# A change to a kernel

A Trainium2 kernel in Tile. Each change is traced through the code before it is run; then its result is given, and at the end why.

## The inputs

From the reference program:

~~~python
D_MODEL = 1024
BATCH = 1
SEQ = 512
DEPTH = 2
CHUNK = 64
N_A_LAYERS = DEPTH // 2
N_B_LAYERS = DEPTH - N_A_LAYERS
HEAD_DIM = 64
N_MIX_HEADS = (3 * D_MODEL // 4) // HEAD_DIM
D_MIX = N_MIX_HEADS * HEAD_DIM
N_MEM_HEADS = 4
D_MEMQ = D_MODEL - D_MIX
N_MEM = 256
LORA_W = 64
LORA_A = 64
LORA_V = 32
LORA_G = 128
LN_X_EPS = 64e-5
RMS_EPS = 1e-6
LEFT_CHUNKS = 8
BAND = (LEFT_CHUNKS + 1) * CHUNK
PAD_LEN = LEFT_CHUNKS * CHUNK
REL_CLIP = 256
REL_TABLE = CHUNK + REL_CLIP
D_FF = 256 * ((8 * D_MODEL // 3 + 255) // 256)
CONV_W = 3
kernel_name = 'hybrid_rwkv7_chunkattn_yoco_mem'
~~~

The reference program's inputs, by name, type and shape:

~~~text
x: float32 [1, 512, 1024]
mem: float32 [1, 256, 1024]
mem_norm: float32 [1024]
ln1: float32 [2, 1024]
ln2: float32 [2, 1024]
w_out: float32 [2, 1024, 1024]
w_mem_kv: float32 [2, 1024, 512]
ffn_in: float32 [2, 1024, 5632]
ffn_conv: float32 [2, 3, 2816]
ffn_conv_b: float32 [2, 2816]
ffn_out: float32 [2, 2816, 1024]
a_w_in: float32 [1, 1024, 2560]
a_mu_rkv: float32 [1, 3, 768]
a_mu_x: float32 [1, 3, 1024]
a_w0: float32 [1, 768]
a_w1: float32 [1, 1024, 64]
a_w2: float32 [1, 64, 768]
a_a0: float32 [1, 768]
a_a1: float32 [1, 1024, 64]
a_a2: float32 [1, 64, 768]
a_g1: float32 [1, 1024, 128]
a_g2: float32 [1, 128, 768]
a_k_k: float32 [1, 768]
a_k_a: float32 [1, 768]
a_r_k: float32 [1, 12, 64]
a_lnx_w: float32 [1, 768]
a_lnx_b: float32 [1, 768]
a_mu_v: float32 [0, 1024]
a_v0: float32 [0, 768]
a_v1: float32 [0, 1024, 32]
a_v2: float32 [0, 32, 768]
ln_kv: float32 [1024]
w_kv: float32 [1024, 1536]
b_w_in: float32 [1, 1024, 1024]
b_rel: float32 [1, 12, 320]
ln_f: float32 [1024]
~~~

## The kernel

This version passes the check below. Parts that the changes do not touch are left out, as marked.

~~~python
import math
from contextlib import ExitStack
import numpy as np
import concourse.bass as bass
import concourse.tile as tile
from concourse import mybir
from concourse._compat import with_exitstack
F32 = mybir.dt.float32
F32R = mybir.dt.float32r
AF = mybir.ActivationFunctionType
ALU = mybir.AluOpType
AX = mybir.AxisListType
I32 = mybir.dt.int32
PSUM = bass.MemoryType.PSUM
P = 128
S = 512
# ... lines 17 to 19 left out
NMEM = 256
# ... lines 21 to 43 left out
_CST = [("ident", 128), ("ones_d", 2), ("blk1", 128), ("blkc", 128), ("hs1", 2), ("hsm", 2),
        ("m1", 128), ("i64", 64), ("x0", 128)]
# ... lines 46 to 51 left out
def _constants():
# ... lines 53 to 58 left out
    same = (i[:, None] // 64) == (i[None, :] // 64)
    put("ident", np.eye(P, dtype=f))
# ... lines 61 to 69 left out
    put("i64", (s == t).astype(f))
# ... lines 71 to 73 left out
def weave(gens, tc=None):
    live = [[g[0], float(g[1]), 0.0, 0.0, g[2] if len(g) > 2 else 0, None] for g in gens]
    now = 0.0
    while live:
# ... lines 78 to 93 left out
        cost, wait = y if isinstance(y, tuple) else (y, 0)
        now += cost
        e[2] += cost
        e[3] = now + wait
W_AT = {"whi": 0, "wlo": 32}
# ... lines 99 to 101 left out
def trunk_kernel(ctx, tc, A, out):
    nc = tc.nc
    PE, V, SC, GP = nc.tensor, nc.vector, nc.scalar, nc.gpsimd
    cp = ctx.enter_context(tc.tile_pool(name="cp", bufs=1))
# ... lines 106 to 108 left out
    def wtile(name, dt=F32R, tag=None, at=None, slot=None):
        if name in turns:
# ... lines 111 to 115 left out
            at = W_AT[name] if at is None else at
        else:
            at = at or 0
        t = wp.tile([P, 1056], dt, name=name, tag=tag or name, bufs=1 if name in turns else 2)
        return t[:, at:at + 1024]
    banks = {}
    def open_banks(stack, **n):
        for k, b in n.items():
            banks[k] = stack.enter_context(tc.tile_pool(name="ps" + k, bufs=b, space=PSUM))
    open_banks(ctx, D=2)
    cst = cp.tile([P, NCST], F32, name="cst")
    vec = cp.tile([P, NVEC + 28], F32, name="vec")[:, :NVEC]
    r1h = cp.tile([P, KD, S], F32R, name="r1h", tag="r1h")
    r1l = cp.tile([P, KD, S], F32R, name="r1l", tag="r1l")
    acc = cp.tile([P, S], F32, name="acc")
    rho = cp.tile([P, S], F32, name="rho")
    rc = cp.tile([P, 12], F32, name="rc")[:, :4]
    def C(name, lo=0, n=None):
        o, w = COFF[name]
        return cst[:, o + lo:o + lo + (w if n is None else n)]
# ... lines 136 to 139 left out
    def ps_s(shape=(P, S)):
        return banks["S"].tile(list(shape), F32, name="pss", tag="pss")
# ... lines 142 to 145 left out
    def ups():
        return ps_s((P, 8, 64))
    def open_tmp(stack, n):
        banks["tmp"] = stack.enter_context(tc.tile_pool(name="ep", bufs=n))
# ... lines 150 to 153 left out
    def split_w(raw, n, src=None, pin=lambda i: i, first=False, hold=False, at=None):
        hi = wtile("whi", at=at)
        lo = wtile("wlo", at=at)
        high = lambda: pin(SC.copy(hi[:, :n], raw))
        def low():
            if src is not None:
                pin(SC.activation(lo[:, :n], raw, AF.Copy, scale=-1.0))
                GP.dma_start(lo[:, :n], src, accum_op=ALU.add)
# ... lines 162 to 169 left out
    def raw_w(src, n=1024):
        raw = wtile("wraw", F32)
        raw_at[0] = nc.sync.dma_start(raw[:, :n], src)
        return raw[:, :n]
    def load_w(src, n=1024, lo=None, at=None):
        return split_w(raw_w(src, n), n, src if (lo_on[0] if lo is None else lo) else None, at=at)
    def mm3(ps, wh, wl, ah, al, start, stop):
        PE.matmul(ps, wh, ah, start=start, stop=False)
        PE.matmul(ps, wh, al, start=False, stop=False)
        PE.matmul(ps, wl, ah, start=False, stop=stop)
# ... lines 180 to 184 left out
    def dense(ps, units, act, order=None, start=True, stop=True):
        ks = [(w, j, k) for w, kk in units for j, k in enumerate(kk)]
        if order is not None:
            ks = [next(q for q in ks if q[2] == k) for k in order]
        for n, ((wh, wl), j, k) in enumerate(ks):
# ... lines 190 to 193 left out
        for n, ((wh, wl), j, k) in enumerate(ks):
            dense_at[0] = PE.matmul(ps, wl[:, j * P:(j + 1) * P], act(k)[0], start=False,
                                    stop=stop and n == len(ks) - 1)
            if n % 2 or n == len(ks) - 1:
# ... lines 198 to 203 left out
    def split_to(h_, l_, src):
        SC.copy(h_, src)
        V.tensor_tensor(l_, src, h_, op=ALU.subtract)
# ... lines 207 to 219 left out
    def rsqrt_steps(pool, a, n):
# ... lines 221 to 223 left out
        for _ in range(3):
# ... lines 225 to 228 left out
    def norm_tile(src, m, gain, h_, l_):
        if gain is not None and m == KD - 1:
            scaled_split(src, m, gain, h_, l_)
        sq = acc if m == 0 else tmp()
        SC.activation(sq[:], src, AF.Square)
        if m:
            V.tensor_tensor(acc[:], acc[:], sq[:], op=ALU.add)
        if gain is not None and m < KD - 1:
            scaled_split(src, m, gain, h_, l_)
    def scaled_split(src, m, gain, h_, l_):
        return (SC.activation(h_[:, m], src, AF.Copy, scale=Vc(gain, m)),
                V.scalar_tensor_tensor(l_[:, m], src, Vc(gain, m), h_[:, m], op0=ALU.mult, op1=ALU.subtract))
    norm_at = [None]
    na, nr = (cp.tile([P, 8], F32, name=n_) for n_ in ("na", "nr"))
    def norm_steps(acc_, rho_, n=4, rc_=None, tied=False, apart=False, into=(None, None), root=None):
        if tied:
            yield 0, 3000
        ps = ps_s()
        with behind_dense() if tied else ExitStack():
            for t in range(n):
                PE.matmul(ps[:, 2 * t:2 * t + 2], acc_[:, t * P:(t + 1) * P], C("ones_d"), start=True, stop=True)
        a = into[0] or cp.tile([P, 8], F32, name="rha", tag="rha")
        V.tensor_scalar(a[:, :n], ps[:, 0:2 * n:2], RMS_EPS, None, op0=ALU.add)
        r = root(cp, a[:, :n], n) if root else rsqrt_small(cp, a[:, :n], n, into[1])
        if rc_ is not None:
            V.tensor_copy(rc_[:, :n], r[:, :n])
        yield n * 220, 4000
        bc = tmp()
        norm_at[0] = V.tensor_copy(bc[:, :n * P].rearrange("p (t c) -> p t c", c=P), r[:, :n].unsqueeze(2).to_broadcast([P, n, P]))
        if apart:
            yield 0
        pt = ps_s()
        for t in range(n):
            PE.transpose(pt[:, t * P:(t + 1) * P], bc[:, t * P:(t + 1) * P], C("ident"))
        SC.copy(rho_, pt[:, :n * P])
# ... lines 264 to 279 stand in the diff
                    qt = q2 * 2 + qq
                    SC.activation(pp_[:, qq * 256:(qq + 1) * 256], ps[:, qq * 256:(qq + 1) * 256], AF.Exp,
                          bias=st[:, qt:qt + 1], accum_out=st[:, 4 + qt:5 + qt])
                V.reciprocal(st[:, 8 + q2 * 2:10 + q2 * 2], st[:, 4 + q2 * 2:6 + q2 * 2])
                for qq in range(2):
                    qt = q2 * 2 + qq
# ... lines 286 to 299 stand in the diff
                for hh in range(2):
                    hs = slice(hh * 64, hh * 64 + 64)
                    PE.matmul(pso[hs, :], vm[l][:, kt, (f * 2 + hh) * 64:(f * 2 + hh + 1) * 64], pts[f, hh, kt],
# ... lines 303 to 320 stand in the diff
            ps = ps_d()
            pre.append((w, ps))
            yield from dense(ps[:], [(w, K8)], act, order=order, stop=False)
    def out_proj(l, act, taken, xT, order, pre=(), done=()):
        for m in range(KD):
            if m < len(pre):
                w, ps = pre[m]
                run(dense(ps[:], [(w, K8)], act, order=[k for k in order if k not in done], start=False))
            else:
                w = load_w(A["w_out"][l, m])
# ... lines 331 to 335 left out
    def ffn(l, hp, U, T, new_x, xT, after=None, tokens=None):
# ... lines 337 to 342 left out
        def prod(ps, w, x, late=False):
            (wh, wl), o, *ol = w
            ol = ol[0] if ol else o
            for ks in ((0, 1, 2), (3,)) if late else (range(4),):
                for k in ks:
                    for n in range(2):
                        PE.matmul(ps, wh[:, o + k * P:o + k * P + P], x[k][n], start=k == n == 0, stop=False)
                for k in ks:
# ... lines 351 to 354 left out
        h1, h2 = slice(0, 256), slice(256, 512)
        G1, S2, G2, V2, S3, S1, V1 = range(7)
        S4 = V1
        class Seven:
# ... lines 359 to 368 left out
            def rest_apart(self):
                self.lows = [tmp(F32R) for _ in range(2)]
                for n, low in enumerate(self.lows):
                    SC.activation(low[:], self.raw[:, G2 + n], AF.Copy, scale=-1.0)
                    GP.dma_start(low[:], self.second[:, n], accum_op=ALU.add)
            def rest(self):
                self.low = wtile("wlv", tag="wraw", at=W_NARROW)
                keep(SC.activation(self.low[:], self.pair(G2), AF.Copy, scale=-1.0))
                GP.dma_start(self.low[:].rearrange("p (a s) -> p a s", a=2), self.second, accum_op=ALU.add)
            def rest1(self):
                self.slot = 1 + self.j % 2
                self.low1 = wtile("wlo", at=W_NARROW, slot=self.slot)
# ... lines 381 to 396 left out
            def high(self, what, n=1024):
                hi = wtile("whi", at=W_NARROW)
                keep(SC.copy(hi[:, :n], self.pair(what) if n > S else self.raw[:, what]))
                return hi
            def lower(self, what, hi, n=1024):
                lo = wtile("wlo", at=W_NARROW, slot={S3: 0, S4: self.slot, G1: self.slot}[what])
# ... lines 403 to 425 left out
            def frame(self, prev2, prev, nxt, norm=None, ending=None):
# ... lines 427 to 429 left out
                f1, f2, f3, self.f4 = (ps_f() for _ in range(4))
# ... lines 431 to 502 left out
        def ending():
            j = NFF - 1
            last7 = made[j - 1]
            src = A["ffn_in"][l, j]
            made[j - 2].end2()
            wg = split_w(raw_w(src[0]), 1024, src[0], keep, True, True)
# ... lines 509 to 521 left out
            wv_raw = raw_w(src[1])
# ... lines 523 to 544 left out
        BLOCK = {"g1": 0, "v1": 1, "g2": 2, "v2": 3}
        def fetch(raw, *names, add=False):
            for name in names:
                src = A["ffn_out7"][l, BLOCK[name]].rearrange("p (k s) -> p k s", k=7)
                for k in range(0, 7, 2):
                    ks = slice(k, min(k + 2, 7))
                    if add:
                        GP.dma_start(raw[:, ks], src[:, ks], accum_op=ALU.add)
                    else:
                        nc.sync.dma_start(raw[:, ks], src[:, ks])
# ... lines 555 to 557 left out
        def two_parts(hl, src, pin=lambda i: i):
# ... lines 559 to 573 left out
        def rows(pss, act, k0, ch, first, last):
            hi, lo, n = ch
            for t, ps in pss:
                ts = slice(t * P, t * P + P)
                for i in range(n):
                    for a in act:
                        PE.matmul(ps[:], a[:, k0 + i, ts], hi[:, i * S:i * S + S],
                                  start=bool(first) and (first is True or t in first) and a is act[0] and i == 0, stop=False)
            for t, ps in pss:
                ts = slice(t * P, t * P + P)
                for i in range(n):
                    PE.matmul(ps[:], act[0][:, k0 + i, ts], lo[:, i * S:i * S + S], start=False, stop=bool(last) and t in last and i == n - 1)
        def seventh(pss, raw, act, first=True, last=True, read=None, side=()):
            pss, side = list(enumerate(pss)), iter(side)
# ... lines 588 to 598 left out
        def plain(pss, half, cs, new, ends=(), order=(0, 1, 2, 3), side=(), at=None):
# ... lines 600 to 607 left out
        def out_by_seven():
# ... lines 609 to 613 left out
            two = range(2)
# ... lines 615 to 622 left out
            at = []
# ... lines 624 to 664 left out
            turn = lambda th, mh, t: lambda _: after.turn(th, mh, blk, (t,))
# ... lines 666 to 688 left out
            plain(pe + pc, 1, range(4), (0, 1, 2, 3), (2, 3), (2, 3, 0, 1), side(1, 1) if tokens else [id, *side(1, 0), lambda _: after.post((0, 1, 2, 3), slice(0, S))])
            for t in two:
                closed(1, t, 1, pc[t])
            if tokens:
                tokens.out(1, two, blk)
            def read(t):
# ... lines 695 to 697 left out
                else:
                    if t:
                        after.meanwhile()
                    after.turn(0, 1, blk, (t,))
            seventh(pe, rs, operand(sl), first=False, read=read,
                    side=() if tokens else [id, after.load, *side(1, 1), lambda _: after.post((4, 5, 6, 7), h2)])
# ... lines 704 to 758 left out
    top, bot = slice(0, 64), slice(64, 128)
    HS = (top, bot)
    actx = ExitStack()
    open_banks(actx, S=4, L=2)
    open_tmp(actx, 6)
    lp = actx.enter_context(tc.tile_pool(name="lp", bufs=1))
    kmT0 = lp.tile([P, 2, NMEM], F32, name="kmT0")
# ... lines 766 to 782 left out
    def kt_(name, shape=(P, S), bufs=None, dt=F32):
        if bufs is None:
            return kp.tile(list(shape), dt, name=name, tag=name)
        return kp.tile(list(shape), dt, name=name, tag=name, bufs=bufs)
# ... lines 787 to 795 left out
    xs = [Tt3[:, 0:2].rearrange("p m c t -> p m (c t)"),
          kt_("MQ", (P, 8, 128))[:].rearrange("p a b -> p (a b)").rearrange("p (m s) -> p m s", m=2)]
    xs += [flat(kt_("AR", (P, NCH, 2, 64), bufs=2), 2) for _ in range(2)]
    lraw = wtile("wraw", F32)
    for m in range(KD):
        nc.sync.dma_start(xs[m // 2][:, m % 2], A["xT"][:, m])
        if m in (0, 2):
            u = slice(m * 256, m * 256 + 512)
# ... lines 804 to 811 left out
    for _ in range(6):
# ... lines 813 to 817 left out
    mh, ml = (flat(kt_("ML", (P, 2, NCH, 192), bufs=2), 12)[:, 0:8].bitcast(F32R) for _ in range(2))
    macc = kt_("W", (P, 8, 64))[:].rearrange("p c t -> p (c t)")
    mrc = lp.tile([P, 4], F32, name="mrc")
    def lora_split(idx, raw, parts=1):
        hi, lo = zip(*((wtile("whi"), wtile("wlo"))
                       for _ in range(2)))
        held.update((n_, (turns[n_] + 1 + i_) % 3) for n_ in turns for i_ in range(2))
        mraw = flat(kt_("KB", (P, NCH, 3, 64), bufs=2), 1)[:, 0, 0:1024]
# ... lines 826 to 828 left out
        for k in range(0, 8, n):
            s = slice(k * P, (k + n) * P)
# ... lines 831 to 846 left out
    with tc.issue_after(last_x[0].ins), tc.issue_after(last_x[1].ins):
# ... lines 848 to 854 left out
        V.tensor_copy(blk1[:], C("blk1"))
# ... lines 856 to 864 left out
        for X in Xs:
            V.tensor_copy(X[:, :, 0], C("x0").rearrange("p (m i) -> p m i", i=16)[:, :, 0])
    for t_ in Tts:
        for h in range(2):
            GP.memset(t_[h * 64 + 32:h * 64 + 64, :, 0:32], 0.0)
    def lora_pair(idx, w, wm):
        pa, pb = ps_l(), ps_l()
        two = dense(pa[:], [(w, K8)], hact), dense(pb[:], [(wm, K8)], hact)
        for n in (0, 0, 1, 1) + (0, 1) * 6 + (0,) * 4 + (1,) * 4 if idx == 0 else (0,) * 12 + (1,) * 12:
            yield next(two[n])
# ... lines 875 to 890 left out
    def mem_kv():
        norm = norm_steps(macc[:, :NMEM], macc[:, NMEM:], 2, mrc, True, False, (None, None), rsqrt_steps)
        yield next(norm)
        yield next(norm)[0]
        for l in range(2):
            km, vm_ = (kmT0, vm0) if l == 0 else (tmp(F32, (P, 2, 256)) for _ in range(2))
            for f in range(2):
                w = load_w(A["w_memk"][l, f])
                ps = ps_l()
                yield from dense(ps[:, :NMEM], [(w, K8)], pair_of(mh, ml))
                yield from norm
                V.tensor_tensor(km[:, f], ps[:, :NMEM], macc[:, NMEM:], op=ALU.mult)
            ps = [ps_l(), ps_l()]
            for u in range(2):
                wh, wl = load_w(A["w_memv"][l, u])
                for j in range(4):
                    k = u * 4 + j
                    for t in range(2):
                        ws = slice(j * 256, (j + 1) * 256)
                        ts = slice(t * P, (t + 1) * P)
                        pt = ps[t][:, :256]
                        PE.matmul(pt, mh[:, k, ts], wh[:, ws], start=k == 0, stop=False)
                        PE.matmul(pt, ml[:, k, ts], wh[:, ws], start=False, stop=False)
                        PE.matmul(pt, mh[:, k, ts], wl[:, ws], start=False, stop=k == 7)
                    yield 650
            for t in range(2):
                SC.activation(vm_[:, t], ps[t][:, :256], AF.Copy, scale=mrc[:, t:t + 1])
            if l:
                nc.sync.dma_start(kv1[0], km)
                nc.sync.dma_start(kv1[1], vm_)
    MEMKV_COST = 2 * (16 * 648 + 8 * 650) + 600
# ... lines 922 to 927 stand in the diff
            for t in range(4):
                PE.matmul(ps[:, 2 * t:2 * t + 2], sq[:, t * P:(t + 1) * P], C(sel), start=True, stop=True)
        a = kt_("hra", (P, 8), bufs=2)
        fix(a[:], ps[:, 0:8])
        r = rsqrt_steps(kp, a[:], 8)
        yield 700, 3000
        bc = tmp()
        V.tensor_copy(bc[:].rearrange("p (g c) -> p g c", c=64), r[:].unsqueeze(2).to_broadcast([P, 8, 64]))
        pt = bank()
        for t in range(4):
            PE.transpose(pt[:, t * P:(t + 1) * P], bc[:, t * P:(t + 1) * P], C("ident"))
        yield pt
    rsc = lp.tile([P, 3], F32, name="rsc")
    for n_, v_ in enumerate((RS_B / 2, RS_D / 2, LN_X_EPS)):
        GP.memset(rsc[:, n_:n_ + 1], v_)
    def head_wide(src, fix, bank, tied=False):
        sq, hi, lo = tmp(), tmp(F32R), tmp(F32R)
        SC.activation(sq[:], src, AF.Square)
        split_to(hi[:], lo[:], sq[:])
        ps = bank()
# ... lines 948 to 961 left out
    U = [(c, h, HS[h], HS[1 - h]) for c in range(NCH) for h in range(2)]
    MC = 16 * 80
    d2s = [dp.tile([2, 8, 2, 4, NCH, 32], F32, name="d2" + "ab"[n_], tag="d2" + "ab"[n_]) for n_ in range(2)]
    def prepare(i, T):
# ... lines 966 to 968 left out
        wa = kt_("wa", (P, 2, P))
        for h in range(2):
            nc.sync.dma_start(wa[HS[h]], A["wa2"][i].rearrange("p (a f) -> p a f", a=2))
        wah = kt_("wah", (P, 2, P), dt=F32R)
        wal = kt_("wal", (P, 2, P), dt=F32R)
        split_to(wah[:], wal[:], wa[:])
        pz = ps_s()
        pa = ps_s()
# ... lines 977 to 984 left out
        th = kt_("a")
        SC.activation(th[:], pa[:], AF.Tanh, scale=0.5, bias=aw0h[:, i:i + 1])
        def proj(j, nm, nxt):
# ... lines 988 to 991 left out
            yield from dense(ps[:], [(w, K8)], hact)
            p_ = tmp()
            V.tensor_tensor(p_[:], ps[:], rho[:], op=ALU.mult)
            d = kt_("v", bufs=2) if nm == "v" else kt_("krv", bufs=2)
# ... lines 996 to 998 left out
        dE = kt_("dE", (P, NCH), bufs=3)
        Ei = kt_("Ei")
        KB = kt_("KB", (P, NCH, 3, 64), bufs=2)
        AR = kt_("AR", (P, NCH, 2, 64), bufs=2)
        Tt = Tts[i % 3]
        bon = kt_("bon", bufs=3)
        kn = kt_("kn")
        kh = kt_("kh")
# ... lines 1007 to 1013 left out
        def keys():
            k = T["k"]
            SC.activation(kn[:], k[:], AF.Copy, scale=kneg[:, i:i + 1])
            if i in WIDE_K:
                hr = head_wide(kn[:], lambda o, p: V.tensor_scalar(o, p, 1e-24, None, op0=ALU.max), ps_s, i < NPAIR - 1)
            else:
                sq = tmp()
                SC.activation(sq[:], kn[:], AF.Square)
                hr = head_rsqrt(sq, "hs1", lambda o, p: V.tensor_scalar(o, p, 1e-24, None, op0=ALU.max), ps_s, i < NPAIR - 1)
# ... lines 1023 to 1037 left out
            Lc = kt_("Lc", (P, NCH, 32), bufs=2)
            d1 = dp.tile([2, 4, NCH, 16, 16], F32, name="d1", tag="d1", bufs=2)
            for u in range(4):
                rw = slice(u * 32, u * 32 + 32)
# ... lines 1042 to 1045 left out
            T["scores"] = pe, SC.copy(KB[:, :, 2, :], KB[:, :, 0, :])
            Lr = kt_("Lr", (P, 16, 16))
# ... lines 1048 to 1051 left out
            X, X0 = Xs[i % 2], C("x0").rearrange("p (m i) -> p m i", i=16)
            for q in range(15):
                k, n = q // 2 + 1, 15 - q
                L1 = Lr[:, q + 1:, q:q + 1]
                if q == 0:
                    u = kt_("Xu", (P, 120))
# ... lines 1058 to 1067 left out
                u = kt_("Xu", (P, 120))
# ... lines 1069 to 1078 left out
            Tc = kt_("Tc", (P, NCH, 32))
# ... lines 1080 to 1083 left out
        def bonus():
# ... lines 1085 to 1091 left out
            pb = ps_s()
# ... lines 1093 to 1098 left out
        at = {1: decay(), n0: kk, n0 + 3: kk, n0 + 6: kk, n0 + 8: bo}
        for n, y in enumerate(chain(proj(1, "k", 0), proj(0, "r", 2), proj(2, "v", None))):
            yield y
            if n + 1 in at:
                y = next(at[n + 1])
# ... lines 1104 to 1110 left out
    def front(i, T, nxt=None):
        v, KB, AR, Tt, Lc, Tc = c3(T["v"][:]), T["KB"], T["AR"], T["Tt"], T["Lc"], T["Tc"]
        ML = kt_("ML", (P, 2, NCH, 192), bufs=2)
        for c4 in range(2):
            ps = [ps_s((P, 4, 128)) for _ in range(2)]
            for c in range(4):
                cc = c4 * 4 + c
                for h in range(2):
                    PE.matmul(ps[h][:, c], KB[HS[h], cc, 1 - h:3 - h].rearrange("p s t -> p (s t)"),
                              AR[HS[h], cc].rearrange("p s t -> p (s t)"), start=True, stop=True)
            for h in range(2):
                V.tensor_tensor(ML[:, h, c4 * 4:c4 * 4 + 4, 0:128], ps[h][:],
                                C("m1").unsqueeze(1).to_broadcast([P, 4, 128]), op=ALU.mult)
            yield 1000
        Rq = kt_("Rq", (P, 8, 64), bufs=2)
        SC.copy(Rq[:], AR[:, :, 1, :])
        VT = kt_("VT", (P, 3, NCH, 64), bufs=2)
        def rows_kb():
            ps = [ups(), ups()]
            for c in range(8):
                for h in range(2):
                    PE.transpose(ps[h][:, c], KB[HS[h], c, 1 - h:3 - h].rearrange("p s t -> p (s t)"),
                                 cst[HS[h], I64:I64 + 64])
            for h in range(2):
                SC.copy(ML[:, h, :, 128:192], ps[h][:])
        def rows_av():
            ps = [ups(), ups()]
            for c in range(8):
                for h in range(2):
                    PE.matmul(ps[h][HS[h], c], AR[HS[h], c, 0], cst[HS[h], I64:I64 + 64], start=True, stop=True)
                for h in range(2):
                    PE.matmul(ps[h][HS[1 - h], c], v[HS[h], c], C("blkc", h * 64, 64)[HS[h]], start=True, stop=True)
# ... lines 1143 to 1148 left out
        if nxt is not None:
            yield lambda: "scores" in nxt
        else:
            yield 0, 9000
        def tied():
            order = ExitStack()
            for ins in (dense_at[0],) if nxt is None else (nxt["keys"], *nxt["scores"]):
                order.enter_context(tc.issue_after(ins.ins))
            return order
        Tn = kt_("Tn", (P, NCH, 32))
# ... lines 1159 to 1162 left out
        ps = ps_s((P, 8, 16))
        for c2 in range(0, 8, 2):
            with tied():
                for c in (c2, c2 + 1):
                    for u in range(4):
                        rw = slice(u * 32, u * 32 + 32)
# ... lines 1169 to 1172 left out
        Y = kt_("Y", (P, NCH, 16))
        with tied():
            SC.copy(Y[:], ps[:])
            for u in range(4):
                rw = slice(u * 32, u * 32 + 32)
# ... lines 1178 to 1181 left out
        ps = ps_s((P, 8, 16))
        for c in range(8):
            for u in range(4):
                rw = slice(u * 32, u * 32 + 16)
# ... lines 1186 to 1188 left out
        for u in range(4):
            rw = slice(u * 32, u * 32 + 16)
# ... lines 1191 to 1194 left out
    def own_tiles():
        return (kt_("W", (P, 8, 64)), kt_("MQ", (P, 8, 128)), kt_("X", (P, 8, 32)), kt_("Tl", (P, NCH, 32)),
                kt_("g2h", (P, P), dt=F32R), kt_("g2l", (P, P), dt=F32R), ps_l)
    def other_tiles():
        ar = kt_("AR", (P, NCH, 2, 64), bufs=2)[:].rearrange("p c s t -> p (c s t)")
        part = lambda o, n: ar[:, o:o + 8 * n].rearrange("p (c t) -> p c t", c=8)
        mq = kt_("KB", (P, NCH, 3, 64), bufs=2)[:].rearrange("p c s t -> p (c s t)")[:, 0:1024]
        mq = mq.rearrange("p (c t) -> p c t", c=8)
        g = kt_("Lr", (P, 2, P), dt=F32R)
        return part(0, 64), mq, part(512, 32), part(768, 32), g[:, 0], g[:, 1], ps_d
    def back(i, T, dst, tiles=own_tiles, go=None):
        Rq, dE, bon, ML, VT, Tt = (T[n] for n in ("Rq", "dE", "bon", "ML", "VT", "Tt"))
        W, MQ, X5, Tl, g2h, g2l, bank = tiles()
        for lo in (slice(0, 32), slice(64, 96)):
            V.transpose(Tl[lo], Tt[lo, :, 0:32])
        ps = ups()
        for c, h, ap, vp in U:
            lo, hi_ = slice(h * 64, h * 64 + 32), slice(h * 64 + 32, h * 64 + 64)
            PE.matmul(ps[hi_, c, 0:32], ML[lo, h, c, 32:64], Tl[lo, c], start=True, stop=True,
                      tile_position=(h * 64, h * 64 + 32))
        for h in range(2):
            hi_ = slice(h * 64 + 32, h * 64 + 64)
            SC.copy(X5[hi_], ps[hi_, :, 0:32])
        yield 650
        ps = ups()
# ... lines 1220 to 1223 left out
        ps = ups()
        for c, h, ap, vp in U:
            lo, hi_ = slice(h * 64, h * 64 + 32), slice(h * 64 + 32, h * 64 + 64)
            PE.matmul(ps[lo, c, 0:32], X5[hi_, c], Tt[hi_, c, 32:64], start=True, stop=True,
                      tile_position=(h * 64 + 32, h * 64))
        for h in range(2):
            lo = slice(h * 64, h * 64 + 32)
            SC.copy(Tt[lo, :, 32:64], ps[lo, :, 0:32])
        yield 650, 400
        for c4 in (slice(0, 4), slice(4, 8)):
            ps = ps_s((P, 4, 2, 64))
            for c in range(c4.start, c4.stop):
                for h in range(2):
                    PE.matmul(ps[HS[h], c % 4], Tt[HS[h], c], VT[HS[h], h:3:2 - h, c], start=True, stop=True)
            SC.copy(W[:, c4], ps[:, :, 0])
            for h in range(2):
                SC.copy(VT[HS[h], h, c4], ps[HS[h], :, 1])
# ... lines 1241 to 1243 left out
        for c4 in (slice(0, 4), slice(4, 8)):
            ps = ps_s((P, 4, 128))
            for c in range(c4.start, c4.stop):
                for h in range(2):
                    PE.matmul(ps[HS[h], c % 4], W[HS[h], c], ML[HS[h], h, c, 64:192], start=True, stop=True)
            V.tensor_tensor(MQ[:, c4, 64:128], ps[:, :, 64:128], C("i64").unsqueeze(1).to_broadcast([P, 4, 64]), op=ALU.add)
# ... lines 1250 to 1261 left out
        for c in range(8):
            for h in range(2):
                PE.matmul(psy[HS[h], c], VT[:, h, c], ML[:, h, c, 64:128], start=c == 0, stop=False)
        yield 1700
        for c in range(8):
            if 0 < c < 7:
                for h in range(2):
                    PE.matmul(psc[HS[h], c], MQ[HS[h], c, 64:128], St[HS[h], c], start=True, stop=True)
                V.scalar_tensor_tensor(St[:, c + 1], psc[:, c], dE[:, c:c + 1], G[:, c], op0=ALU.mult, op1=ALU.add)
                yield 150
            if c:
                for h in range(2):
                    PE.matmul(psy[HS[h], c], St[HS[h], c], MQ[HS[h], c, 0:64], start=False, stop=c == 7)
# ... lines 1275 to 1278 left out
        if i in WIDE_Y:
            hr = head_wide(yc[:], lambda o, p: SC.activation(o, p, AF.Identity, scale=1 / 64, bias=rsc[:, 2:3]), ps_s)
# ... lines 1281 to 1286 left out
        if i not in WIDE_Y:
            hr = head_rsqrt(sq, "hsm", lambda o, p: V.tensor_scalar(o, p, LN_X_EPS, None, op0=ALU.add), ps_s)
# ... lines 1289 to 1297 left out
        dst(i, yc, pg)
# ... lines 1299 to 1307 left out
    def q_mem(src, act, qm):
        for f in range(2):
            w = load_w(src(f))
            ps = ps_d()
            yield from dense(ps[:], [(w, K8)], act)
            V.scalar_tensor_tensor(qm[f], ps[:], 0.125, rho[:], op0=ALU.mult, op1=ALU.mult)
    def dst_mem(f, pso):
        SC.copy(r1h[:, 6 + f], pso[:])
        V.tensor_tensor(r1l[:, 6 + f], pso[:], r1h[:, 6 + f], op=ALU.subtract)
    def flush_mix():
        for m in range(4):
            t_ = tmp()
            with tc.issue_after(Ts[NPAIR - 1]["sent"].ins):
                nc.sync.dma_start(t_[:], mixd[m])
            split_to(r1h[:, m], r1l[:, m], t_[:])
            yield 1
    def chain(*gs_):
        for g in gs_:
            yield from g
    def lora_one():
        with tc.issue_after(norm_at[0].ins):
            *_, lw_ = lora_split(1, lora_load(1))
        yield from lora_pair(1, *lw_)
        held.clear()
    lora0 = lora_pair(0, *lw)
    for _ in range(20):
        next(lora0)
    Ts = [{} for _ in range(NPAIR)]
# ... lines 1336 to 1342 left out
    for _ in range(5):
        next(first)
    memT = [flat(kt_("AR", (P, NCH, 2, 64), bufs=2), 4) for _ in range(2)]
    for u in range(2):
        nc.sync.dma_start(memT[u], A["memT"][:, 4 * u:4 * u + 4])
    with tc.issue_after(norm_at[0].ins):
        for m in range(KD):
            sq = macc[:, :NMEM] if m == 0 else tmp()[:, :NMEM]
            SC.activation(sq, memT[m // 4][:, m % 4], AF.Square)
            if m:
                V.tensor_tensor(macc[:, :NMEM], macc[:, :NMEM], sq, op=ALU.add)
        for m in range(KD):
            src = memT[m // 4][:, m % 4]
            SC.activation(mh[:, m], src, AF.Copy, scale=Vc("mem_norm", m))
            V.scalar_tensor_tensor(ml[:, m], src, Vc("mem_norm", m), mh[:, m], op0=ALU.mult, op1=ALU.subtract)
# ... lines 1358 to 1361 left out
    weave([(first, .981 * PREP_COST), (chain(lora_one(), mem_kv()), 16 * 648 + MEMKV_COST)])
    act1 = hact
    pre = []
    lo_on[0] = 1
    for st_ in range(NPAIR - 1):
        gens = [(front(st_, Ts[st_], Ts[st_ + 1]), 1.069 * FRONT_COST), (prepare(st_ + 1, Ts[st_ + 1]), .971 * PREP_COST)]
        if st_ > 0:
            gens.insert(0, (back(st_ - 1, Ts[st_ - 1], dst_mix), 1.003 * BACK_COST))
        weave(gens, tc)
    qmA = [kt_("kn")[:], kt_("kh")[:]]
# ... lines 1372 to 1380 stand in the diff
        yield 0, ns
    def told(g, n):
        yield from g
        over.add(n)
    def ahead():
        yield lambda: "mem" in over and "state" in Ts[NPAIR - 1]
        yield from out_ahead(0, act1, AHEAD, 2, pre)
    AHEAD = [0, 1, 2, 3, 4, 6, 7]
    a_, b_ = NPAIR - 2, NPAIR - 1
    weave([(told(back(a_, Ts[a_], dst_mix), "back"), 1.5 * BACK_COST),
# ... lines 1391 to 1397 stand in the diff
    mid = ctx.enter_context(tc.tile_pool(name="mid", bufs=1))
    xT = mid.tile([P, KD, S], F32, name="xT")
    def new_r(i, r, dt):
        return (cp, mid)[r - 1].tile([P, KD, S], dt, name=f"r{r}" + "hl"[i], tag=f"r{r}" + "hl"[i])
    r2h, r2l = (new_r(i, 2, F32R) for i in range(2))
    for m in range(0, KD, 2):
        nc.sync.dma_start(xT[:, m:m + 2], A["xT"][:, m:m + 2])
    act2 = pair_of(r2h, r2l)
    fctx = ExitStack()
    open_banks(fctx, S=2, F=4)
# ... lines 1408 to 1411 left out
    class Back:
        def __init__(self):
            self.open = {}
        def turn(self, th, mh, blk, ts=(0, 1)):
            if 0 in ts:
                self.open[th, mh] = [ps_s((P, 2, 2, P)) for _ in range(2)]
            pss = self.open[th, mh]
            for t in ts:
                for i in range(4):
                    PE.transpose(pss[i // 2][:, i % 2, t], blk(th, t, mh)[:, i * P:i * P + P], C("ident"))
            if 1 in ts:
                for n in range(2):
                    x_ = xT[:, mh * 4 + n * 2:mh * 4 + n * 2 + 2, th * 256:th * 256 + 256]
                    V.tensor_tensor(x_, x_, pss[n][:].rearrange("p m t c -> p m (t c)"), op=ALU.add)
        def load(self, _):
            self.first = [load_w(A["wB"][i]) for i in range(2)]
        def meanwhile(self):
            self.pq = [ps_d() for _ in range(2)]
# ... lines 1430 to 1432 left out
        def post(self, ms, ts):
            for gain, (h_, l_) in (("ln1_1", (r2h, r2l)), (None, (None, None)), ("ln_kv", self.kv)):
                for m in ms:
                    x_ = xT[:, m, ts]
                    if gain:
                        SC.activation(h_[:, m, ts], x_, AF.Copy, scale=Vc(gain, m))
                        V.scalar_tensor_tensor(l_[:, m, ts], x_, Vc(gain, m), h_[:, m, ts], op0=ALU.mult, op1=ALU.subtract)
                        continue
                    sq = acc if m == 0 else tmp()
                    SC.activation(sq[:, ts], x_, AF.Square)
                    if m:
                        V.tensor_tensor(acc[:, ts], acc[:, ts], sq[:, ts], op=ALU.add)
# ... lines 1445 to 1452 left out
    with ExitStack() as bctx:
        open_banks(bctx, S=6)
        open_tmp(bctx, 4)
        bp = bctx.enter_context(tc.tile_pool(name="bp", bufs=1))
        ap_ = bctx.enter_context(tc.tile_pool(name="ap", bufs=2))
# ... lines 1458 to 1462 left out
        def put_aside(m, src):
            t_ = tmp()
            SC.copy(t_[:], src)
            nc.sync.dma_start(mixb[m], t_[:])
        def take_back(*ms):
            for m in ms:
                yield lambda: (m if m < 4 else f"m{m - 6}") in done
                t_ = tmp()
                nc.sync.dma_start(t_[:], mixb[m])
                split_to(r2h[:, m], r2l[:, m], t_[:])
                yield 1
        done = set()
        LAG = 3
        UNITS = [0, 1, "m0", "m1", 2, 3, 4, 5]
        def after_unit(i, n):
            at = UNITS.index(i) - n
            return lambda: at < 0 or UNITS[at] in done
        def q_proj(i, T, unit=None):
# ... lines 1481 to 1483 left out
            yield from dense(ps[:], [(w, K8)], act2)
            q_split(ps, T)
        def q_split(ps, T):
            q = tmp()
            V.scalar_tensor_tensor(q[:], ps[:], 0.125, rho[:], op0=ALU.mult, op1=ALU.mult)
            qs = ap_.tile([P, 2, S], F32R, name="qs", tag="qs", bufs=3)
            for h in range(2):
                SC.copy(qs[HS[h], h], q[HS[h]])
                V.tensor_tensor(qs[HS[1 - h], h], q[HS[h]], qs[HS[h], h], op=ALU.subtract)
            T["q"] = qs
        def k_proj(i, T, ps=None):
            yield after_unit(i, 2)
            if ps is None:
                w = load_w(A["w_kvk"][i])
                ps = ps_d()
                yield from dense(ps[:], [(w, K8)], act1)
            k_ = tmp()
            V.tensor_tensor(k_[:], ps[:], rho[:], op=ALU.mult)
            ks = ap_.tile([P, 2, S], F32R, name="ks", tag="ks")
            kl = ap_.tile([P, 2, S], F32R, name="kl", tag="kl")
            for h in range(2):
                SC.copy(ks[HS[h], h], k_[HS[h]])
                SC.copy(ks[HS[1 - h], h], k_[HS[h]])
                for rows_ in HS:
                    V.tensor_tensor(kl[rows_, h], k_[HS[h]], ks[HS[h], h], op=ALU.subtract)
            T["k"] = ks, kl
        vS = {}
        def v_proj(g, wv=None):
            yield lambda: g < 2 or 2 * g - 3 in done
            vS[g] = ap_.tile([P, 4, 256], F32, name="vS", tag="vS")
            wv = wv or [load_w(A["w_kvv"][g, u], at=W_NARROW) for u in range(2)]
            for t2 in range(2):
                pp_ = ps_d() if g else ps_s()
                for t in (2 * t2, 2 * t2 + 1):
                    pt = pp_[:, (t % 2) * 256:(t % 2) * 256 + 256]
                    ts = slice(t * P, (t + 1) * P)
                    for k in range(8):
                        wh, wl = wv[k // 4]
                        ws = slice((k % 4) * 256, (k % 4 + 1) * 256)
                        PE.matmul(pt, r1h[:, k, ts], wh[:, ws], start=k == 0, stop=False)
                        PE.matmul(pt, r1l[:, k, ts], wh[:, ws], start=False, stop=False)
                        PE.matmul(pt, r1h[:, k, ts], wl[:, ws], start=False, stop=k == 7)
                        yield 324
                    SC.activation(vS[g][:, t], pt, AF.Copy, scale=rc[:, t:t + 1])
        def attention(i, T):
            yield lambda: "k" in T and i // 2 in vS
            qs, (ks, kl) = T["q"], T["k"]
            big = [ap_.tile([P, S], F32, name="big", tag="big", bufs=3) for hh in range(2)]
            for hh in range(2):
                nc.sync.dma_start(big[hh], A["rel"][i][:, hh])
                GP.memset(big[hh][0:64, 448:512], -1e30)
            pts = [ap_.tile([P, 4, S], F32, name="ptT", tag="ptT", bufs=3) for hh in range(2)]
            sbs = {}
            def rows(hh, qt):
                n = (qt + 1) * P
                st = ap_.tile([P, 4], F32, name="st", tag="st", bufs=6)
                ps = ps_s()
                qc = slice(qt * P, (qt + 1) * P)
                PE.matmul(ps[:, :n], qs[:, hh, qc], ks[:, hh, :n], start=True, stop=False)
                PE.matmul(ps[:, :n], qs[:, hh, qc], kl[:, hh, :n], start=False, stop=True)
                yield n * 0.94
                sb = sbs[hh, qt] = ap_.tile([P, S], F32, name="sb", tag="sb", bufs=4)
                V.tensor_tensor_reduce(sb[:, :n], ps[:, :n], big[hh][:, S - n:S], -1.0, 3e38,
                                       op0=ALU.add, op1=ALU.min, accum_out=st[:, 0:1])
# ... lines 1548 to 1567 stand in the diff
                    PE.matmul(pso[HS[hh], kt * P:], vS[i // 2][:, kt, (i % 2 * 2 + hh) * 64:(i % 2 * 2 + hh + 1) * 64],
                              pts[hh][:, kt, kt * P:], start=kt == 0, stop=kt == 3)
            yield 2300
            done.add(i)
            if i < 4:
                put_aside(i, pso[:])
            else:
                SC.copy(r2h[:, i], pso[:])
                V.tensor_tensor(r2l[:, i], pso[:], r2h[:, i], op=ALU.subtract)
        ATT_COST = 2 * 1280 * 1.7 + 2300
        Tb = [{} for _ in range(NPAIR)]
# ... lines 1579 to 1582 left out
        wk, pk = load_w(A["w_kvk"][0]), ps_s()
# ... lines 1584 to 1586 left out
        run(dense(pq[1][:], [(first[1], K8)], act2, order=K8[4:8], start=False))
        next(norm)
        run(dense(pk[:], [(wk, K8)], act1, order=K8[4:8], start=False))
        wv = [load_w(A["w_kvv"][0, u], at=W_NARROW) for u in range(2)]
        run(norm)
        for i in range(2):
            q_split(pq[i], Tb[i])
        run(chain(k_proj(0, Tb[0], pk), v_proj(0, wv)))
        ptB = {}
        def pt_tile(f, hh, kt):
            if f not in ptB:
                ptB[f] = ap_.tile([P, 4, S], F32, name="ptT", tag="ptT", bufs=3)
            return ptB[f][:, hh * 2 + kt]
        Tm = [{}, {}]
        def mem_qk(f):
            yield from q_proj(6 + f, Tm[f], f"m{f}")
            yield after_unit(f"m{f}", 2)
            ks = ap_.tile([P, 2, S], F32R, name="ks", tag="ks")
            kl = ap_.tile([P, 2, S], F32R, name="kl", tag="kl")
            for h in range(2):
                SC.copy(ks[HS[h], h, :NMEM], kmT1[HS[h], f])
                SC.copy(ks[HS[1 - h], h, :NMEM], kmT1[HS[h], f])
# ... lines 1609 to 1618 stand in the diff
        def wait_for(c):
            yield c
        memB = mem_attention(1, score_b, 430, dst_memb,
                             lambda hh, q2: ap_.tile([P, S], F32, name="sb", tag="sb", bufs=4), pt_tile)
        pre = []
        att = [attention(i, Tb[i]) for i in range(NPAIR)]
        weave([(chain(*att[:2], wait_for(lambda: "k" in Tm[1]), memB, *att[2:]), NPAIR * ATT_COST + mem_cost(430)),
               (chain(k_proj(1, Tb[1]), mem_qk(0), mem_qk(1), v_proj(1), *qk(2), *qk(3), v_proj(2), q_proj(4, Tb[4]),
                      q_proj(5, Tb[5]), take_back(0, 1), k_proj(4, Tb[4]), take_back(2, 6, 7), k_proj(5, Tb[5]),
                      take_back(3),
                      out_ahead(1, act2, [0, 1, 2, 6, 7, 3], 2, pre)),
                1.05 * (5 * 16 * 648 + 2 * 32 * 324 + 12 * 648))])
    outs = out.rearrange("(t p d) -> t p d", t=4, p=P)
    with ExitStack() as fctx:
        open_banks(fctx, S=2, F=4)
        open_tmp(fctx, 6)
        hp = fctx.enter_context(tc.tile_pool(name="hpB", bufs=1))
        class Tokens:
            def __init__(self):
                self.ss = cp.tile([P, 8], F32, name="ss")
# ... lines 1639 to 1641 left out
            def rest(self, t, mh, o, op):
                ps = ps_s()
                for i in range(4):
                    PE.transpose(ps[:, i * P:i * P + P], xT[:, mh * 4 + i, t * P:t * P + P], C("ident"))
# ... lines 1646 to 1656 left out
            def out(self, th, ts, blk):
                ss, n = self.ss, len(ts)
                for t in ts:
                    self.square(th, t, 1, blk)
                o_ = 2 * th + ts[0]
                a = cp.tile([P, 8], F32, name="fa", tag="fa")
                V.scalar_tensor_tensor(a[:, :n], ss[:, o_:o_ + n], RMS_EPS, ss[:, 4 + o_:4 + o_ + n], op0=ALU.add, op1=ALU.add)
                r_ = rsqrt_small(cp, a[:, :n], n)
                for t in ts:
                    rt, o, o2 = r_[:, t - ts[0]:t - ts[0] + 1], blk(th, t, 0), blk(th, t, 1)
# ... lines 1667 to 1683 left out
def layout(i):
    g = {k: np.asarray(v) for k, v in i.items()}
    A = {}
    A["xT"] = np.ascontiguousarray(g["x"][0].T.reshape(KD, P, S).transpose(1, 0, 2))
    A["memT"] = np.ascontiguousarray(g["mem"][0].T.reshape(KD, P, NMEM).transpose(1, 0, 2))
# ... lines 1689 to 1693 left out
    for l in range(2):
        v[f"ln1_{l}"] = g["ln1"][l]
        v[f"ln2_{l}"] = g["ln2"][l]
        for j in range(3):
            v[f"cw{j}_{l}"] = g["ffn_conv"][l, j]
        v[f"cb_{l}"] = g["ffn_conv_b"][l]
    A["vec"] = np.ascontiguousarray(np.concatenate([_cols(v[n]) for n, _ in _VEC], axis=1))
# ... lines 1701 to 1719 left out
    for l in range(2):
        w = g["ffn_out"][l].reshape(NFF, P, 2, S)
        tiles = lambda ks, h: w[list(ks), :, h].transpose(1, 0, 2).reshape(P, -1)
# ... lines 1723 to 1733 left out
def kernel(**inputs):
    import concourse.bacc as _bacc
    import concourse.tile as _tile
    from concourse import mybir as _mybir
    from concourse.bass_utils import run_bass_kernel_spmd as _run
    A = layout(inputs)
    nc = _bacc.Bacc("TRN2", target_bir_lowering=False, num_devices=1)
    arrays, aps = {}, {}
    for name, a in A.items():
# ... lines 1743 to 1750 left out
~~~

## The check

Each version is built for the chip and then run in the instruction-level simulator with its race detector on. The run must end, and the outputs must be finite and agree with the reference within bounds. A version can fail by a data race, a semaphore race, a deadlock, NaN or inf, wrong values, a read of memory that it has not written, or a refusal by the build. The simulator fills memory that was never written with NaN and refuses most reads of bytes that still belong to an earlier tile. Tile gives a tile its slot at its first write; tiles of one tag take their slots in the order in which the code first writes them, while other ready work may be reordered; a deadlock over slots is found when the kernel is built. The race detector takes semaphore waits and drains, with what follows from them, as order. Queue order serves between TensorE's matmuls and transposes, except in the row-tile case below; on another engine it does not order a compute instruction's write after an earlier compute instruction's read, whatever the distance. It also counts as data races, when nothing orders them, two engines on one PSUM bank and 32-partition quadrant, reads included; two matmuls from different row tiles of one tiling mode into one bank and quadrant; and two Pool instructions in which different Q7 cores both read or both write the same 16 partitions, the cores being counted from each operand's start partition. A wait on an engine's compute instruction covers its earlier compute instructions. Most reads of SBUF or PSUM bytes last written under another tensor's name are refused, padding included.

## Change 1, to the kernel above

~~~diff
--- before.py
+++ after.py
@@ -264,16 +264,28 @@
         yield n * 110
     def norm_rho(*args):
         run(norm_steps(*args))
+    def turned(two):
+        for s in range(2):
+            for n, (o, at, src, of) in enumerate(two):
+                i = s ^ n
+                PE.transpose(o[:, at + i * 64:at + i * 64 + 64], src[i * 64:i * 64 + 64, of:of + P], C("i64")[i * 64:i * 64 + 64])
     def mem_attention(l, score, cost, dst, pr_tile, pt_tile):
         prs, pts = {}, {}
-        def rows(f, hh):
-            st = cp.tile([P, 16], F32, name="mst", tag="mst", bufs=2)
-            for q2 in range(2):
+        def scores(f, hhs, q2):
+            ps = {hh: ps_s() for hh in hhs}
+            for qq in range(2):
+                score({hh: ps[hh][:, qq * 256:(qq + 1) * 256] for hh in hhs}, f,
+                      slice((q2 * 2 + qq) * P, (q2 * 2 + qq + 1) * P))
+            return ps
+        def rows(f, hhs):
+            sts = {hh: cp.tile([P, 16], F32, name="mst", tag="mst", bufs=2) for hh in hhs}
+            for q2, hh in [(q2, hh) for q2 in range(2) for hh in hhs]:
                 pp_ = prs[f, hh, q2] = pr_tile(hh, q2)
-                ps = ps_s()
-                for qq in range(2):
-                    score(ps[:, qq * 256:(qq + 1) * 256], f, hh, slice((q2 * 2 + qq) * P, (q2 * 2 + qq + 1) * P))
-                yield cost
+                st = sts[hh]
+                if hh == hhs[0]:
+                    pss = scores(f, hhs, q2)
+                    yield cost * len(hhs)
+                ps = pss[hh]
                 V.tensor_reduce(st[:, q2 * 2:q2 * 2 + 2], ps[:].rearrange("p (a b) -> p a b", a=2),
                                 axis=AX.X, op=ALU.max, negate=True)
                 for qq in range(2):
@@ -286,14 +298,14 @@
                     V.tensor_scalar(pp_[:, qq * 256:(qq + 1) * 256], pp_[:, qq * 256:(qq + 1) * 256],
                                     st[:, 8 + qt:9 + qt], None, op0=ALU.mult)
         def turn(f, hh):
+            ps = [ps_s() for _ in range(2)]
+            for qt in range(4):
+                turned([(ps[kt], qt * P, prs[f, hh, qt // 2], (qt % 2) * 256 + kt * P) for kt in range(2)])
+                if qt % 2:
+                    yield 270
             for kt in range(2):
-                ps = ps_s()
-                for qt in range(4):
-                    o = (qt % 2) * 256 + kt * P
-                    PE.transpose(ps[:, qt * P:(qt + 1) * P], prs[f, hh, qt // 2][:, o:o + P], C("ident"))
-                yield 430
                 t_ = pts[f, hh, kt] = pt_tile(f, hh, kt)
-                SC.copy(t_, ps[:])
+                SC.copy(t_, ps[kt][:])
         def values(f):
             pso = ps_s()
             for kt in range(2):
@@ -303,18 +315,26 @@
                               start=kt == 0, stop=kt == 1)
             yield 1720
             dst(f, pso)
-        for f in range(2):
-            for hh in range(2):
-                yield from rows(f, hh)
-                n = f * 2 + hh
-                if n > 0:
-                    yield from turn((n - 1) // 2, (n - 1) % 2)
-                if n == 2:
+        if l == 0:
+            for f in range(2):
+                yield from rows(f, (0, 1))
+                yield from turn(f, 0)
+                yield from turn(f, 1)
+                if f:
                     yield from values(0)
-        yield from turn(1, 1)
+        else:
+            for f in range(2):
+                for hh in range(2):
+                    yield from rows(f, (hh,))
+                    n = f * 2 + hh
+                    if n > 0:
+                        yield from turn((n - 1) // 2, (n - 1) % 2)
+                    if n == 2:
+                        yield from values(0)
+            yield from turn(1, 1)
         yield from values(1)
     def mem_cost(score):
-        return 2 * (2 * (2 * score + 2 * 430) + 1720)
+        return 2 * (2 * (2 * score + 2 * 270) + 1720)
     def out_ahead(l, act, order, n, pre):
         for m in range(n):
             w = load_w(A["w_out"][l, m])
@@ -922,6 +942,7 @@
     def c3(ap):
         return ap.rearrange("p (c t) -> p c t", c=NCH)
     I64 = COFF["i64"][0]
+    QUADS = ((0, 0), (1, 1), (0, 1), (1, 0))
     def head_rsqrt(sq, sel, fix, bank, tied=False):
         ps = bank()
         with behind_dense() if tied else ExitStack():
@@ -1372,9 +1393,10 @@
     spare = flat(kt_("KB", (P, NCH, 3, 64), bufs=2), 3)
     ptA = [spare[:, 0], spare[:, 1], spare[:, 2], E[:].rearrange("p c t -> p (c t)")[:, :S]]
     prA = [kt_("a"), kt_("Ei")]
-    def score_a(ps, f, hh, qc):
-        PE.matmul(ps, qmA[f][HS[hh], qc], kmT0[HS[hh], f], start=True, stop=True)
-    mA = mem_attention(0, score_a, 860, dst_mem, lambda hh, q2: prA[q2] if hh else kt_("krv", bufs=2),
+    def score_a(ps, f, qc):
+        for hh, n in QUADS:
+            PE.matmul(ps[hh][HS[n]], qmA[f][HS[hh], qc.start + n * 64:qc.start + n * 64 + 64], kmT0[HS[hh], f], start=True, stop=True)
+    mA = mem_attention(0, score_a, 450, dst_mem, lambda hh, q2: prA[q2] if hh else kt_("krv", bufs=2),
                        lambda f, hh, kt: ptA[hh * 2 + kt])
     over = set()
     def later(ns):
@@ -1391,7 +1413,7 @@
            (chain(front(b_, Ts[b_]), later(6000), back(b_, Ts[b_], dst_mix, other_tiles, lambda: "back" in over)),
             1.5 * (FRONT_COST + BACK_COST)),
            (told(chain(q_mem(lambda f: A["wA"][18 + f], hact, qmA), flush_mix(), mA), "mem"),
-            16 * 648 + mem_cost(860)),
+            16 * 648 + mem_cost(450)),
            (ahead(), 14 * 648)], tc)
     lo_on[0] = 0
     actx.close()
@@ -1548,20 +1570,21 @@
                 SC.activation(sb[:, :n], sb[:, :n], AF.Exp, scale=-1.0, bias=st[:, 0:1], accum_out=st[:, 1:2])
                 V.reciprocal(st[:, 2:3], st[:, 1:2])
                 V.tensor_scalar(sb[:, :n], sb[:, :n], st[:, 2:3], None, op0=ALU.mult)
-            def turn(hh, qt):
+            def turn(qt):
                 n = (qt + 1) * P
-                pst_ = ps_s()
+                ps = [ps_s() for _ in range(2)]
                 for kt in range(qt + 1):
-                    PE.transpose(pst_[:, kt * P:(kt + 1) * P], sbs[hh, qt][:, kt * P:(kt + 1) * P], C("ident"))
-                yield n * 0.85
-                SC.copy(pts[hh][:, 0:qt + 1, qt * P:(qt + 1) * P], pst_[:, :n].rearrange("p (a b) -> p a b", b=P))
-            us = [(hh, qt) for qt in range(4) for hh in range(2)]
-            for n, u in enumerate(us):
-                yield from rows(*u)
-                if n >= LAG:
-                    yield from turn(*us[n - LAG])
-            for u in us[-LAG:]:
-                yield from turn(*u)
+                    turned([(ps[hh], kt * P, sbs[hh, qt], kt * P) for hh in range(2)])
+                    if kt % 2 or kt == qt:
+                        yield 270 if kt % 2 else 135
+                for hh in range(2):
+                    SC.copy(pts[hh][:, 0:qt + 1, qt * P:(qt + 1) * P], ps[hh][:, :n].rearrange("p (a b) -> p a b", b=P))
+            for qt in range(4):
+                yield from rows(0, qt)
+                yield from rows(1, qt)
+                if qt:
+                    yield from turn(qt - 1)
+            yield from turn(3)
             pso = ps_s()
             for kt in range(4):
                 for hh in range(2):
@@ -1609,10 +1632,11 @@
                 for rows_ in HS:
                     V.tensor_tensor(kl[rows_, h, :NMEM], kmT1[HS[h], f], ks[HS[h], h, :NMEM], op=ALU.subtract)
             Tm[f]["k"] = ks, kl
-        def score_b(ps, f, hh, qc):
+        def score_b(pss, f, qc):
             ks, kl = Tm[f]["k"]
-            PE.matmul(ps, Tm[f]["q"][:, hh, qc], ks[:, hh, :NMEM], start=True, stop=False)
-            PE.matmul(ps, Tm[f]["q"][:, hh, qc], kl[:, hh, :NMEM], start=False, stop=True)
+            for hh, ps in pss.items():
+                PE.matmul(ps, Tm[f]["q"][:, hh, qc], ks[:, hh, :NMEM], start=True, stop=False)
+                PE.matmul(ps, Tm[f]["q"][:, hh, qc], kl[:, hh, :NMEM], start=False, stop=True)
         def dst_memb(f, pso):
             put_aside(6 + f, pso[:])
             done.add(f"m{f}")
~~~

### Trace

1. The diff, hunk by hunk.
 - `turned`: new helper. It issues 64-row `PE.transpose` calls with `C("i64")` halves, each writing 64 columns on all 128 partitions.
 - `scores`/`rows`: one or two heads at a time, one S bank per head, and `mst` statistics per head (bufs=2).
 - `turn` in `mem_attention`: two S banks open together, filled through `turned`, copied out afterwards.
 - Schedule of `mem_attention`: a separate order for `l == 0`; `mem_cost` changes.
 - `QUADS` and `score_a`: each score is cut into 64-query halves; cost 860 becomes 450.
 - `attention.turn`: both heads at once, through `turned`; `LAG` is no longer used there.
 - `score_b`: takes a dict of banks.

2. `turned`, operand shapes. The stationary input is `src[i*64:i*64+64, of:of+P]`, [64, 128]. The identity is `C("i64")[i*64:i*64+64]`, [64, 64]. The output is [128, 64] fp32. The constant comes from `put("i64", (s == t).astype(f))` and is 64 wide; `rows_kb` already uses both of its halves as identities through `cst[HS[h], I64:I64 + 64]`. Query rows 64..127 land in columns at+64..at+127, where a full 128-row transpose would put them. Shapes and values are right.

3. `score_a`, row tiles. `QUADS` gives (hh, n) = (0,0), (1,1), (0,1), (1,0). The stationary `qmA[f][HS[hh], ...]` is [64, 64], and the output is `ps[hh][HS[n]]`, [64, 256]. Bank `ps[0]` receives only row tile 0, in column tiles 0 and 64. Bank `ps[1]` receives only row tile 64. For qc.start = 384 and n = 1 the queries are 448..511, in bounds. Can two row tiles meet in one bank here? No: the index `ps[hh]` ties bank to row tile. The four writes cover all 128 partitions over both 256-column halves before `V.tensor_reduce` reads them.

4. `turned`, row tiles. Take `turn(0, 0)` at qt = 0: `two` = [(ps[0], 0, prs, 0), (ps[1], 0, prs, 128)].
 - s=0, n=0: i=0, row tile 0, ps[0] columns 0..63.
 - s=0, n=1: i=1, row tile 64, ps[1] columns 64..127.
 - s=1, n=0: i=1, row tile 64, ps[0] columns 64..127.
 - s=1, n=1: i=0, row tile 0, ps[1] columns 0..63.
 Each bank is therefore written by both row tiles, on all four quadrants, in one tiling mode (64 rows by 128 columns). Columns are disjoint, but the bank is the unit that conflicts.

5. Does anything order the first and third transposes? Both write ps[0], with only the second between them on the PE queue. The third shares its row tile with the second, not with the first. No consumer sits between them: `SC.copy(t_, ps[kt][:])` comes only after all four qt. The Trainium skill, in "PSUM — Partial Sum Buffer", says that different row tiles may not access one bank at the same time and that software must synchronise them; it records the collision as measured within one tiling mode. Its TensorE page lets different row tiles run concurrently, and completion in program order does not keep their writes apart in time. Tile gives such a pair queue order only. The check does not accept queue order across row tiles, so this is a race.

6. Could the alternation close it? It puts neighbouring instructions on different banks, but it adds no wait between instructions 1 and 3, nor between 2 and 4. The next call, qt = 1, starts with row tile 0 into ps[0] after row tile 64 wrote it, which is the same conflict. By contrast, `rows_kb` writes `ps[h][:, c]` from `KB[HS[h], ...]`, one row tile per bank. The suspicion stands.

7. `attention.turn`. With qt = 0, `turned` gets (ps[0], 0, sbs[0,0], 0) and (ps[1], 0, sbs[1,0], 0), the same pattern. At qt = 3 it repeats for kt 0..3. All columns up to n are written before the copy. `sb` has bufs=4: `rows(0,1)` and `rows(1,1)` fill slots 3 and 4, then `turn(0)` reads 1 and 2 before qt = 2 takes them. The slot use closes; the row-tile conflict is here as well.

8. The `l == 0` order against `ptA`. The tiles come from `lambda f, hh, kt: ptA[hh * 2 + kt]`, which ignores f. Old order: rows(1,0), turn(0,1), values(0), then turn(1,0). New order:
 - f=0: rows, turn(0,0), turn(0,1) fill ptA[0..3].
 - f=1: rows, then turn(1,0) overwrites ptA[0], ptA[1], and turn(1,1) overwrites ptA[2], ptA[3].
 - then `values(0)` reads `pts[0, hh, kt]`, the same four APs.
 So values(0) multiplies the first pair's V columns by the second pair's probabilities. Dependencies follow program order, so this is finite but wrong in `dst_mem(0, pso)`. It is a second fault.

9. Remaining places. `mst` holds 2 tiles for 2 heads, and the next pair is first written after the previous pair's readers. `krv` (bufs=2) serves hh=0 for q2 = 0, 1, and turn(0,0) is written before f=1 reuses it. `score_b` gets a dict with one key per call and its matmuls use full K, so it has no row tiles. Its `ptT` tiles are separate per f. S bank pressure grows to two open tiles in `turn`. Some other holders of S banks are in left-out lines, so a slot cycle cannot be totalled; no printed line shows one. All new outputs are fp32 in PSUM and legal.

10. Weighing. Two faults are established: both row tiles writing one bank in `turned`, and values(0) reading overwritten probabilities. The first is met at the first `turn(0, 0)`, during the run and on every schedule, since nothing orders the pair. The second shows only when the output is compared. The forecast is a data race on a PSUM bank.

Verdict before the run: it fails with a data race (chance of passing: 3 in 100).

### Result

The version failed with a data race.

~~~text
PsumBankConflict: PSUM bank conflict (core 0): PE WRITE(pss_4490) and the earlier PE WRITE(pss_4490) both use PSUM bank 3, partitions 0-31, and nothing orders them: the earlier instruction is PE instruction #2451 and engine PE is only synchronized with PE instructions through #2444. PSUM collision: two Tensor Engine matmuls from different row tiles (stationary operands at SBUF partitions 0 and 64, tiling mode 64x128) write the same PSUM bank quadrant (partitions 0-127 and 0-127) without ordering. The PE array runs different row tiles of one tiling mode concurrently; on trn2 this is NRT error 1004 (PSUM_COLLISION) at 4 or more fp32 columns per matmul and silently wrong sums at 1-2 columns.
Prior Instruction I-4492 :  PE Matmult wait:S[DVE_49]>=605 out=[dt.float32@pss_4490_set:[[512, 128], [1, 64]]] in=[dt.float32@cst_66_set+518:[[710, 64], [1, 64]], dt.float32@krv_4434_set:[[512, 64], [1, 128]]] start_tensor_calc=True stop_tensor_calc=True is_transpose=True tile_size=(64, 128) tile_position=(0, 0) 
Current Instruction I-4494 :  PE Matmult out=[dt.float32@pss_4490_set+64:[[512, 128], [1, 64]]] in=[dt.float32@cst_66_set+45958:[[710, 64], [1, 64]], dt.float32@krv_4434_set+32768:[[512, 64], [1, 128]]] start_tensor_calc=True stop_tensor_calc=True is_transpose=True tile_size=(64, 128) tile_position=(64, 0) 
~~~

## Trying a fix

Steps 4 and 5 found it: I-4492 (tile_position (0, 0), the earlier #2451) and I-4494 ((64, 0)) both write pss_4490, bank 3, with PE synchronized only through #2444. Each row half needs its own bank in both `turn` functions. Step 8's overwritten `ptA` is mended too.

~~~diff
--- before.py
+++ after.py
@@ -269,5 +269,5 @@
             for n, (o, at, src, of) in enumerate(two):
                 i = s ^ n
-                PE.transpose(o[:, at + i * 64:at + i * 64 + 64], src[i * 64:i * 64 + 64, of:of + P], C("i64")[i * 64:i * 64 + 64])
+                PE.transpose(o[i][:, at:at + 64], src[i * 64:i * 64 + 64, of:of + P], C("i64")[i * 64:i * 64 + 64])
     def mem_attention(l, score, cost, dst, pr_tile, pt_tile):
         prs, pts = {}, {}
@@ -301,10 +301,12 @@
             ps = [ps_s() for _ in range(2)]
             for qt in range(4):
-                turned([(ps[kt], qt * P, prs[f, hh, qt // 2], (qt % 2) * 256 + kt * P) for kt in range(2)])
+                turned([(ps, kt * 256 + qt * 64, prs[f, hh, qt // 2], (qt % 2) * 256 + kt * P) for kt in range(2)])
                 if qt % 2:
                     yield 270
             for kt in range(2):
                 t_ = pts[f, hh, kt] = pt_tile(f, hh, kt)
-                SC.copy(t_, ps[kt][:])
+                for i in range(2):
+                    SC.copy(t_.rearrange("p (a b) -> p a b", b=P)[:, :, i * 64:i * 64 + 64],
+                            ps[i][:, kt * 256:kt * 256 + 256].rearrange("p (a b) -> p a b", b=64))
         def values(f):
             pso = ps_s()
@@ -319,8 +321,8 @@
             for f in range(2):
                 yield from rows(f, (0, 1))
+                if f:
+                    yield from values(0)
                 yield from turn(f, 0)
                 yield from turn(f, 1)
-                if f:
-                    yield from values(0)
         else:
             for f in range(2):
@@ -1575,9 +1577,11 @@
                 ps = [ps_s() for _ in range(2)]
                 for kt in range(qt + 1):
-                    turned([(ps[hh], kt * P, sbs[hh, qt], kt * P) for hh in range(2)])
+                    turned([(ps, hh * 256 + kt * 64, sbs[hh, qt], kt * P) for hh in range(2)])
                     if kt % 2 or kt == qt:
                         yield 270 if kt % 2 else 135
                 for hh in range(2):
-                    SC.copy(pts[hh][:, 0:qt + 1, qt * P:(qt + 1) * P], ps[hh][:, :n].rearrange("p (a b) -> p a b", b=P))
+                    for i in range(2):
+                        SC.copy(pts[hh][:, 0:qt + 1, qt * P + i * 64:qt * P + i * 64 + 64],
+                                ps[i][:, hh * 256:hh * 256 + n // 2].rearrange("p (a b) -> p a b", b=64))
             for qt in range(4):
                 yield from rows(0, qt)
~~~

Bank `ps[i]` now receives only row tile 64·i. Two groups of at most 256 columns fill its 512, and the split copies restore the column order. Two S banks per `turn` remain, a demand for which the failing version already built. `values(0)` now precedes the second writes to `ptA`. The remaining risks are the strided copies, a slot cycle from the moved `values(0)`, and a fault further on that the early stop hid. Chance of passing: 83 in 100.

The patched version passed the check.

The pass confirms that one row half per bank removes the conflict; the patched version was not run on a chip. The patch cures the fault by placement and needs no wait between the row halves. Each `turn` now issues four SC copies in place of two, while the 64-row transposes and the two-head order stay. The moved `values(0)` cures step 8's overwrite as the code reads, but no run tested that hunk alone. No other place to mend shows.

## Why change 1 failed

The deciding rule stands in the check's text and in the Trainium skill's PSUM page: two row tiles of one tiling mode may not write one bank and quadrant unordered, and queue order does not serve across row tiles. Before the change, each transpose in the two `turn` functions took all 128 rows with `C("ident")`, so no bank filled there met two row tiles.

A chip could be harmed too, if the two writes overlap in time: the page gives error 1004 at 4 or more fp32 columns per matmul, and each transpose here writes 64. This kernel on a chip was not run.

The trace in hindsight. The forecast of the trace was right. Step 4 decided it by listing which half goes to which bank, and step 5 named the exact pair, first and third.

Step 3 is false in one count: "The four writes cover all 128 partitions over both 256-column halves". One `score_a` call's four writes cover one 256-column half of each of two banks; the second `qq` call fills the other half. Its row-tile conclusion holds.

The second fault, step 8, holds on the code, though no run shows it: `ptA[hh * 2 + kt]` ignores `f`, and `values(0)` came after both f = 1 turns.

Step 9 left the S slot total open for left-out lines; the patched version's pass shows that its own order closes no slot cycle.

To carry over. When a full-height PE transpose is cut into 64-row pieces, list the source's start partition beside the destination bank and quadrants for every piece. Alternating banks adds no order. Where pieces from different row tiles would write one bank and quadrant, give each row tile its own bank or put a real wait between them; here every piece writes all four quadrants, so one row tile per bank is the simple form.
